# A change to a kernel

A Trainium2 kernel in raw Bass. Each change is traced through the code before it is run; then its result is given, and at the end why.

## The inputs

From the reference program:

~~~python
D_MODEL = 2048
BATCH = 1
SEQ = 512
DEPTH = 1
CTX_LEN = 256
GRID_W = 64
W_CONV = 1024
CONV_K = 3
SSM_H = 16
SSM_P = 64
W_SSM = 1024
SSM_G = W_SSM // SSM_H
W_FFT = 1024
FFT_GROUPS = 4
FFT_GW = W_FFT // FFT_GROUPS
N_BRANCH = 3
RMS_EPS = 1e-6
U_OFF = 4 * W_CONV
IN_WIDTH = 4 * W_CONV + 2 * W_SSM + 2 * W_FFT + N_BRANCH * D_MODEL
kernel_name = "hybrid_conv_s5_fnet_parallel_dit_block"
_drawn_inputs = setup_inputs
def setup_inputs(seed: int = 0) -> dict:
    key = jax.random.key(seed)
    ks = jax.random.split(key, 26)
    f32 = jnp.float32
    nrm = lambda k, shape, std: jax.random.normal(k, shape, f32) * std
    inp = {}
    inp['x'] = nrm(ks[0], (BATCH, SEQ, D_MODEL), 1.0)
    inp['c'] = nrm(ks[1], (BATCH, D_MODEL), 1.0)
    inp['ctx'] = nrm(ks[2], (BATCH, CTX_LEN, D_MODEL), 1.0)
    inp['c_ctx'] = nrm(ks[3], (D_MODEL,), 1.0)
    inp['w_ada'] = nrm(ks[4], (DEPTH, D_MODEL, 3 * D_MODEL), 0.5 * D_MODEL ** -0.5)
    inp['b_ada'] = nrm(ks[5], (DEPTH, 3 * D_MODEL), 0.01)
    inp['g_pre'] = 1.0 + nrm(ks[6], (DEPTH, D_MODEL), 0.02)
    inp['g_post'] = 1.0 + nrm(ks[7], (DEPTH, D_MODEL), 0.02)
    inp['w_in'] = nrm(ks[8], (DEPTH, D_MODEL, IN_WIDTH), D_MODEL ** -0.5)
    inp['conv_w'] = nrm(ks[9], (DEPTH, CONV_K, W_CONV), CONV_K ** -0.5)
    inp['ssm_lam_re'] = -0.5 + nrm(ks[10], (DEPTH, 2, SSM_G, SSM_P), 0.01)
    inp['ssm_lam_im'] = (math.pi * jnp.arange(SSM_P, dtype=f32)
                         + nrm(ks[11], (DEPTH, 2, SSM_G, SSM_P), 0.01))
    inp['ssm_log_dt'] = jax.random.uniform(ks[12], (DEPTH, 2, SSM_G), f32,
                                           minval=math.log(1e-3), maxval=math.log(1e-1))
    inp['ssm_b_re'] = nrm(ks[13], (DEPTH, 2, SSM_G, SSM_P, SSM_H), (2 * SSM_H) ** -0.5)
    inp['ssm_b_im'] = nrm(ks[14], (DEPTH, 2, SSM_G, SSM_P, SSM_H), (2 * SSM_H) ** -0.5)
    inp['ssm_c_re'] = nrm(ks[15], (DEPTH, 2, SSM_G, SSM_H, SSM_P), SSM_P ** -0.5)
    inp['ssm_c_im'] = nrm(ks[16], (DEPTH, 2, SSM_G, SSM_H, SSM_P), SSM_P ** -0.5)
    inp['ssm_d'] = nrm(ks[17], (DEPTH, W_SSM), 1.0)
    inp['glu_wa'] = nrm(ks[18], (DEPTH, W_SSM, W_SSM), W_SSM ** -0.5)
    inp['glu_wb'] = nrm(ks[19], (DEPTH, W_SSM, W_SSM), W_SSM ** -0.5)
    inp['fourier_w'] = nrm(ks[20], (DEPTH, W_FFT, W_FFT), W_FFT ** -0.5)
    inp['proj_a'] = nrm(ks[21], (DEPTH, W_CONV, D_MODEL), W_CONV ** -0.5)
    inp['proj_b'] = nrm(ks[22], (DEPTH, W_SSM, D_MODEL), W_SSM ** -0.5)
    inp['proj_c'] = nrm(ks[23], (DEPTH, W_FFT, D_MODEL), W_FFT ** -0.5)
    inp['w_out'] = nrm(ks[24], (DEPTH, D_MODEL, D_MODEL), D_MODEL ** -0.5)
    return inp
def setup_inputs(seed=0):
    import zlib
    import numpy as np
    out = dict(_drawn_inputs(seed))
    spreads = {}
    factors = {'ctx': 64.0,
     'c_ctx': 64.0,
     'b_ada': 4.727,
     'g_pre': 5.057,
     'g_post': 67.201,
     'ssm_lam_re': 64.0,
     'ssm_lam_im': 37.824,
     'ssm_log_dt': 44.936,
     'ssm_b_re': 55.168,
     'ssm_b_im': 54.864,
     'ssm_c_re': 54.632,
     'ssm_c_im': 52.896,
     'ssm_d': 4.103,
     'glu_wa': 3.598,
     'glu_wb': 5.848,
     'proj_b': 3.57,
     'fourier_w': 2.997,
     'proj_c': 2.998}
    for name, (base, spread) in spreads.items():
        noise = np.random.default_rng([zlib.crc32(name.encode()), seed]).standard_normal(out[name].shape)
        drawn = base * np.exp(spread * noise) if base else spread * noise
        out[name] = __import__('jax').numpy.asarray(drawn.astype(out[name].dtype))
    for name, factor in factors.items():
        out[name] = (out[name] * factor).astype(out[name].dtype)
    return out
~~~

## The kernel

This version passes the check below. Parts that the changes do not touch are left out, as marked.

~~~python
import math
import numpy as np
import concourse.bass as bass
from concourse import mybir
F32 = mybir.dt.float32
F32R = mybir.dt.float32r
I32 = mybir.dt.int32
ALU = mybir.AluOpType
ACT = mybir.ActivationFunctionType
D = 2048
T = 512
TC = 256
GRID = 64
W = 1024
H, P, G = 16, 64, 64
FG, FGW = 4, 256
EPS = 1e-6
KD, KW = D // 128, W // 128
TT, CT = T // 128, TC // 128
L = 8
NC, NX = TC // L, T // L
NQ = NC + NX
TU = TC + T
GB = 128 // H
NB = G // GB
PB = GB // 2
COL = dict(xa=0, ba=W, ca=2 * W, za=3 * W, u=4 * W, zb=5 * W, f=6 * W, zc=7 * W, gl=8 * W)
NSLOT = 4
TAB = 2 * (L + 1) * 2 * GB + 2 * 2 * GB * H
GC = 256
UNIT = 8
V_BADA, V_GPRE, V_CONV, V_C, V_CC, V_END = 0, 32, 48, 72, 88, 104
class Count:
    def __init__(self, eng, sem):
        self.eng, self.sem, self.n, self.added = eng, sem, 0, 0
    def add(self, ins):
        ins.then_inc(self.sem, 1)
        self.n = self.n + 1
        self.added += 1
        return self.n
    def wait(self, n=None):
        self.eng.wait_ge(self.sem, self.n if n is None else n)
    def link(self, ins):
        self.add(ins)
        self.wait()
def repeat(eng, n, body, counts=(), peel=0):
    starts = [c.n for c, _ in counts]
    for i in range(peel):
        body(i)
    if peel < n:
        with eng.Fori(peel, n) as i:
            for (c, per), s in zip(counts, starts):
                c.n = i * per + s
            body(i)
    for (c, per), s in zip(counts, starts):
        c.n = s + n * per
def sl(i, size):
    return bass.ds(i * size, size)
def program(nc, x, c, ctx, c_ctx, w_ada, b_ada, g_pre, g_post, w_in, conv_w, lam_re, lam_im, log_dt,
# ... lines 60 to 66 left out
    def at(name, shape, off, dt=F32):
        n = int(np.prod(shape[1:])) * 4
        assert off + n <= top, (name, off, n, top)
        return nc.alloc_sbuf_tensor_at(name, shape, dt, offset=off)
    class Region:
        def __init__(self, start):
            self.p = start
        def __call__(self, name, shape, dt=F32):
            t = at(name, shape, self.p, dt)
            self.p += int(np.prod(shape[1:])) * 4
            self.p = (self.p + 31) // 32 * 32
            return t
# ... lines 79 to 81 left out
    cs = keep("cs", [128, KD, 2])
# ... lines 83 to 87 left out
    wslot = keep("wslot", [128, NSLOT, UNIT * 128])
    hx_at = keep.p
    wlo = at("wlo", [128, NSLOT, UNIT * 128], wslot_at, F32R)
# ... lines 91 to 93 left out
    whi = keep("whi", [128, 2, UNIT * 128], F32R)
# ... lines 95 to 109 left out
    V = r("V", [128, 2, GB, L * H])
    t1 = r("t1", [128, GB * (L + 1) * H * 2])
    Cp = r("Cp", [128, 2, GB, (L + 1) * H])
    VT = r("VT", [128, 2, GB, 128])
    Z = at("Z", [128, 2, 2, PB, NQ], r.p - 2 * GB * 128 * 4)
    M = r("M", [128, GB, 128])
    Tl = r("Tl", [16, GB, 15 * H])
    U = r("U", [128, GB, NQ])
    S = r("S", [128, 2, 2, PB, NQ])
    PH = r("PH", [128, 2, 2, PB, NQ])
    X = r("X", [128, 2, PB, 2, NX])
# ... lines 121 to 153 left out
    ZN = r("ZN", [128, 7, 2, P])
# ... lines 155 to 172 left out
    gsig = r("gsig", [128, T])
    gtm1 = r("gtm1", [128, T])
    gtm2 = r("gtm2", [128, T])
# ... lines 176 to 179 left out
    ones = r("ones", [128, 128])
    pp = at("pp", [128, 2, TT, FGW], r.p)
    gwt = r("gwt", [128, 4, GC])
    gacc = r("gacc", [128, GC])
# ... lines 184 to 186 left out
    GG = r("GG", [128, D])
# ... lines 188 to 190 left out
    gate_dram = nc.dram_tensor("gate_dram", (128, D), F32, kind="Internal").ap()
    tab_dram = nc.dram_tensor("tab_dram", (128, NB * TAB), F32, kind="Internal").ap()
    fw_dram = nc.dram_tensor("fw_dram", (W, W), F32, kind="Internal").ap()
    u_dram = nc.dram_tensor("u_dram", (128, NB * TU), F32, kind="Internal").ap()
    y_dram = nc.dram_tensor("y_dram", (128, NB * T), F32, kind="Internal").ap()
    ss = nc.alloc_psum_tensor("ss", [128, 4, 512], F32)
    ac = nc.alloc_psum_tensor("ac", [128, 4, 512], F32)
    sem = nc.alloc_semaphore
    ada_in, u_out, gw_in = ([sem(f"{name}{i}") for i in range(n)]
                            for name, n in (("ada_in", 4), ("u_out", 2), ("gw_in", 4)))
    w_in_s = [sem(f"w_in{i}") for i in range(NSLOT)]
    ac_free = [sem(f"ac_free{i}") for i in range(4)]
# ... lines 203 to 211 left out
    m_in, x_done, y_ps, y_pre, ph_done, sig_done, bc2, fw_out, hc_done = map(
        sem, "m_in x_done y_ps y_pre ph_done sig_done bc2 fw_out hc_done".split())
    zeroed, y128_ps, mix_done, tab_out, tab_in, u_in, us_done, y_out, y_in = map(
        sem, "zeroed y128_ps mix_done tab_out tab_in u_in us_done y_out y_in".split())
    ht_done, hh_done, w_hi, w_lo, hit_done, hl_done, hs_done, b2_done, ba_done = map(
        sem, "ht_done hh_done w_hi w_lo hit_done hl_done hs_done b2_done ba_done".split())
    ml_done, o_free, gate_used, gate_out, a_done, m_done, ge_in, ge_th, gl_sig = map(
        sem, "ml_done o_free gate_used gate_out a_done m_done ge_in ge_th gl_sig".split())
    gl_done, pw_done, p_cp, p_ps, dft_in, zc_sig, gb_ps, gg_done, gp_in = map(
        sem, "gl_done pw_done p_cp p_ps dft_in zc_sig gb_ps gg_done gp_in".split())
# ... lines 222 to 226 left out
    def ph_merge(branch, mat):
        return (KD // 4, lambda i: [q for j in range(4) for q in
                                    win(COL["gl"] + branch * D, (i, 4, j)) + [(mat, 0, 0, (i, 4, j))]])
# ... lines 230 to 234 left out
    stream = [ph_u, ph_conv, ph_merge(0, proj_a), ph_glu, ph_merge(1, proj_b), ph_f, ph_fw, ph_merge(2, proj_c)]
    U0, A0 = [0], [0]
    ACCS = (4, 4, 8, 12, 8, 4, 8, 8)
# ... lines 238 to 240 left out
    MIX = FG
    def freed(eng, k, i, a):
        eng.wait_ge(ac_free[a % 4], i * (ACCS[k] // 4) + ((A0[k] + a) // 4 + 1
                                                         + (MIX if k >= 6 and a % 4 < 2 else 0)))
    def unit(k, i, j):
        per = len(stream[k][1](0)) if k < 8 else 8
        return i * per + (U0[k] + j), (U0[k] + j) % NSLOT, \
            i * (per * 16 // NSLOT) + ((U0[k] + j) // NSLOT + 1) * 16
# ... lines 249 to 251 left out
    def _(sp):
# ... lines 253 to 258 left out
        def ada_unit(n):
            q, k = n // 4, n % 4
            col = D + q * 512 if q < 4 else (q - 4) * 512
            if n >= 4:
                sp.wait_ge(ada_used, n - 3)
            sp.dma_start(ring[:, n % 4], w_ada[k * 512:(k + 1) * 512, col:col + 512]
                         .rearrange("(k p) c -> p k c", p=128)).then_inc(ada_in[n % 4], 16)
# ... lines 266 to 283 left out
        assert not others
        def gate_loads(br, i, j):
            if j == 0 and (br or not isinstance(i, int)):
                col = i * GC + (br * 4 - 1) * GC
                if not isinstance(col, int):
                    sp.compute_val(col * 4)
                sp.wait_ge(gate_used, i * KD + br * 4 * KD)
                sp.dma_start(gate_dram[:, bass.ds(i * GC + (br * 4 - 1) * GC, GC)], gacc[:, :]).then_inc(gate_out, 16)
            if j == 0 and br == 0 and isinstance(i, int):
                sp.wait_ge(a_done, NB)
                y_store(NB - 1)
                sp.wait_ge(y_out, 16 * L * NB)
                sp.wait_ge(y_ps, NB)
                sp.dma_start(yin[:, :], y_dram[:, :]).then_inc(y_in, 16)
            for r in range(4 * j, 4 * j + 4):
                if not isinstance(i, int):
                    sp.compute_val((i * GC + (2 * D + br * 4 * GC)) * 4)
                if br or not isinstance(i, int) or r > 3:
                    sp.wait_ge(gate_used, i * KD + (br * 4 * KD + r - 3))
                sp.dma_start(gwt[:, r % 4, :],
                             w_ada[r * 128:(r + 1) * 128, bass.ds(i * GC + (2 * D + br * 4 * GC), GC)])\
                    .then_inc(gw_in[r % 4], 16)
        def u_store(i, j):
            if not isinstance(i, int):
                sp.compute_val((i * 2 + j) * (TU * 4))
            sp.wait_ge(ac_free[2 * j], i + 1)
            sp.dma_start(u_dram[:, bass.ds((i * 2 + j) * TU, TU)], uS[:, j, :]).then_inc(u_out[j], 16)
        def tab_load(b):
            if not isinstance(b, int):
                sp.compute_val(b * (TAB * 4))
                sp.wait_ge(cp_done, b)
            sp.dma_start(tab[:, :], tab_dram[:, bass.ds(b * TAB, TAB)]).then_inc(tab_in, 16)
        def u_load(b):
            for l in range(L):
                if not isinstance(b, int):
                    sp.compute_val((b * TU + l * NQ) * 4)
                    sp.wait_ge(y_ps, b)
                    sp.wait_ge(us_done, b)
                sp.dma_start(U[H * l:H * l + H, :, :],
                             u_dram.rearrange("(g h) n -> h g n", h=H)[:, :, bass.ds(b * TU + l * NQ, NQ)])\
                    .then_inc(u_in, 16)
        def y_store(b):
            for l in range(L):
                if not isinstance(b, int):
                    sp.compute_val((b * T + l * NX) * 4)
                sp.wait_ge(y_pre, b + 1)
                sp.dma_start(y_dram.rearrange("(g h) n -> h g n", h=H)[:, :, bass.ds(b * T + l * NX, NX)],
                             ys[H * l:H * l + H, :, :]).then_inc(y_out, 16)
# ... lines 332 to 343 left out
        for k, (turns, units) in enumerate(stream):
            per = len(units(0))
            def body(i):
                if k == 1 and not (isinstance(i, int) and i == 0):
                    tab_load(i)
                for j, (mat, row, col, (ii, m, jj)) in enumerate(units(i)):
                    u = i * per + (U0[k] + j)
                    s = (U0[k] + j) % NSLOT
                    cc = (ii * m + jj) * 128 + col
                    if not isinstance(cc, int):
                        sp.compute_val(cc * 4)
                    if not isinstance(u, int) or u >= NSLOT:
                        sp.wait_ge(w_used, u - (NSLOT - 1))
                    cc = (ii * m + jj) * 128 + col
                    sp.dma_start(wslot[:, s, :].rearrange("p (k c) -> p k c", k=UNIT),
                                 mat[row:row + 1024, bass.ds(cc, 128)]
                                 .rearrange("(k p) c -> p k c", p=128)).then_inc(w_in_s[s], 16)
                    if k == 0 and j % 2 and not (isinstance(i, int) and i == 0):
                        u_store(i - 1, j // 2)
                    if k == 1 and j == 1 and isinstance(i, int) and i == 0:
                        u_store(KW // 2 - 1, 0)
                        u_store(KW // 2 - 1, 1)
                        sp.wait_ge(tab_out, 16 * TAB_STORES)
                        for q in range(2):
                            sp.wait_ge(u_out[q], 8 * NB)
                        sp.wait_ge(w_used, U0[1])
                        tab_load(0)
                        u_load(0)
                    if k == 1 and j == 3 and not (isinstance(i, int) and i == 0):
                        u_load(i)
                        y_store(i - 1)
                    if k == 5 and j == 2 and isinstance(i, int):
                        sp.wait_ge(gate_used, D // GC * KD)
                        sp.dma_start(gate_dram[:, D - GC:D], gacc[:, :]).then_inc(gate_out, 16)
                    if k in (2, 4) and j % 3 == 2:
                        gate_loads(k // 2 - 1, i, j // 3)
# ... lines 380 to 386 left out
            if k == 5:
                sp.wait_ge(fw_out, 32 * FG)
                sp.wait_ge(w_used, U0[5])
                sp.dma_start(dftw[:, :, :], dft_w.rearrange("(k p) c -> p k c", p=128)).then_inc(dft_in, 16)
                sp.dma_start(dftt[:, :, :, :], dft_t.rearrange("a (k p) c -> p a k c", p=128)).then_inc(dft_in, 16)
        for cb in range(4):
            for j in range(8):
# ... lines 394 to 398 left out
                if cb == 0 and j == 3:
                    sp.wait_ge(w_used, U0[-1])
                    sp.wait_ge(gate_out, 16 * (D // GC))
                    sp.dma_start(grow[0:1, :], g_post[0:1, :]).then_inc(gp_in, 16)
                    sp.dma_start(baro[0:1, :], b_ada[0:1, 2 * D:3 * D]).then_inc(gp_in, 16)
# ... lines 404 to 413 left out
    def _(pool):
        st = Count(pool, pool_s)
        g = nc.gpsimd
        st.link(g.memset(ident[:, :], 0.0))
        g.affine_select(out=ident[:, :], in_=ident[:, :], compare_op=ALU.not_equal, fill=1.0, base=0,
                        pattern=[[-1, 128]], channel_multiplier=1).then_inc(id_done, 1)
        pool.wait_ge(pw_tab, 6)
        for k in range(KD):
            pool.wait_ge(hh_done, k + 1)
            g.tensor_tensor(hxl[:, k, :], htmp[:, k % 3, 0:T], hxh[:, k, :].bitcast(F32), ALU.subtract)\
                .then_inc(h_done, 1)
        def lo(k, i, j):
            u, s, _ = unit(k, i, j)
            pool.wait_ge(w_hi, u + 1)
            g.tensor_tensor(wlo[:, s, :], wslot[:, s, :], whi[:, (U0[k] + j) % 2, :].bitcast(F32), ALU.subtract)\
                .then_inc(w_lo, 1)
        def conv_turn(b):
            if not (isinstance(b, int) and b == 0):
                pool.wait_ge(x_done, b)
            re, im = (PH[:, ri].rearrange("p d l q -> p (d l) q") for ri in range(2))
            n, lev = 1, 0
# ... lines 435 to 449 left out
                    lo(1, b, 2)
                if lev == 6:
                    lo(1, b, 3)
            last.then_inc(ph_done, 1)
            for j in range(4, 10):
                lo(1, b, j)
        for j in range(2):
            lo(0, 0, j)
        for i in range(KW // 2):
            for j in range(2, 6):
                lo(0, i, j)
        pool.wait_ge(w_used, U0[1])
        g.memset(PH[:, 0, :, :, 0:1].rearrange("p d l q -> p (d l) q"), 1.0)
        st.link(g.memset(PH[:, 1, :, :, 0:1].rearrange("p d l q -> p (d l) q"), 0.0))
        repeat(pool, NB, conv_turn, [(st, 13)], peel=1)
        def gate_tile(br, i, r):
            n = i * KD + (br * 4 * KD + r)
            pool.wait_ge(gw_in[r % 4], i * 64 + (br * 256 + r // 4 * 16 + 16))
            scale = cs[:, r, 0:1].to_broadcast([128, GC])
            if r == 0:
                if br or not isinstance(i, int):
                    pool.wait_ge(gate_out, i * 16 + br * 64)
                g.tensor_tensor(gacc[:, :], gwt[:, 0, :], scale, ALU.mult).then_inc(gate_used, 1)
            else:
                st.link(g.tensor_tensor(gwt[:, r % 4, :], gwt[:, r % 4, :], scale, ALU.mult))
                pool.wait_ge(gate_used, n)
                g.tensor_tensor(gacc[:, :], gacc[:, :], gwt[:, r % 4, :], ALU.add).then_inc(gate_used, 1)
        def merge_turn(k):
            def body(i):
                for j in range(4):
                    lo(k, i, 3 * j + 2)
                    lo(k, i, 3 * j + 3)
                    for r in (0, 1):
                        gate_tile(k // 2 - 1, i, 4 * j + r)
                    lo(k, i, 3 * j + 4)
                    for r in (2, 3):
                        gate_tile(k // 2 - 1, i, 4 * j + r)
            return body
        pool.wait_ge(y_ps, NB)
        pool.wait_ge(a_done, NB)
        g.memset(ones[:, :], 1.0)
        for k in range(2, 9):
            turns = stream[k][0] if k < 8 else 4
            per = len(stream[k][1](0)) if k < 8 else 8
            if k in (2, 4):
                repeat(pool, turns, merge_turn(k), [(st, KD - 1)], peel=(1 if k == 2 else 0))
            elif k < 8:
                repeat(pool, turns, lambda i: [lo(k, i, j) for j in range(2, per + 2)])
            else:
                repeat(pool, turns - 1, lambda i: [lo(k, i, j) for j in range(2, per + 2)])
                for j in range(2, per):
                    lo(k, turns - 1, j)
    @blk.tensor
    def _(pe):
        mm, tr = nc.tensor.matmul, nc.tensor.transpose
        pe.wait_ge(id_done, 1)
        pe.wait_ge(vec_in, 96)
        tr(ss[:, 0, 0:V_END], vrow[:, :], ident[0:V_END, 0:V_END])
        tr(ss[:, 1, 0:G], drow[:, :, :].rearrange("n l h -> n (l h)"), ident[0:G, 0:G]).then_inc(vec_ps, 1)
        pe.wait_ge(cs_done, 1)
        def ada_half(h):
            for q in range(4 * h, 4 * h + 4):
                if q >= 4:
                    pe.wait_ge(row_cp, q - 3)
                for k in range(4):
                    n = 4 * q + k
                    pe.wait_ge(ada_in[n % 4], 16 * (n // 4 + 1))
                    for j in range(4):
                        last = mm(ac[0:2, q % 4, :], cs[:, 4 * k + j, :], ring[:, n % 4, j, :],
                                  start=(k == 0 and j == 0), stop=(k == 3 and j == 3))
                    last.then_inc(ada_used, 1)
        def cols_half(h):
            pe.wait_ge(row_cp, 4 * h + 4)
            for k in range(KD):
                n = h * KD + k
                last = tr(ss[:, 0, 2 * n:2 * n + 2], rows[:, n * 128:(n + 1) * 128], ident[0:2, 0:2])
            last.then_inc(col_ps, 1)
# ... lines 527 to 561 left out
        def product(k, i, j, nu, a, rhs):
            bank = a % 4
            mix = MIX if k >= 6 and bank < 2 else 0
            if A0[k] + a >= 4 or not isinstance(i, int) or i:
                pe.wait_ge(ac_free[bank], i * (ACCS[k] // 4) + ((A0[k] + a) // 4 + mix))
            for v in range(nu):
                u, s, arrived = unit(k, i, j + v)
                h = (U0[k] + j + v) % 2
                pe.wait_ge(w_hi, u + 1)
                for q in range(UNIT):
                    w = whi[:, h, q * 128:(q + 1) * 128]
                    xh, xl = rhs(v * UNIT + q)
                    mm(ac[:, bank, :], w, xh, start=(v == 0 and q == 0), stop=False)
                    mm(ac[:, bank, :], w, xl, start=False, stop=False)
                pe.wait_ge(w_lo, u + 1)
                for q in range(UNIT):
                    last = mm(ac[:, bank, :], wlo[:, s, q * 128:(q + 1) * 128], rhs(v * UNIT + q)[0],
                              start=False, stop=(v == nu - 1 and q == UNIT - 1))
                last.then_inc(w_used, 1)
        def u_turn(i):
            for j in range(2):
                for a in (2 * j, 2 * j + 1):
                    n = i * 4 + a
                    if a >= 4 or not isinstance(n, int) or n >= 4:
                        pe.wait_ge(ac_free[a], i)
                for v in range(2):
                    u, s, _ = unit(0, i, 2 * j + v)
                    pe.wait_ge(w_hi, u + 1)
                    for q in range(UNIT):
                        n = v * UNIT + q
# ... lines 592 to 599 left out
                        mm(ac[:, 2 * j + 1, 0:TC], w, hcl[:, n, :], start=False, stop=False)
                    pe.wait_ge(w_lo, u + 1)
                    for q in range(UNIT):
                        n = v * UNIT + q
# ... lines 604 to 609 left out
        def conv_turn(b):
# ... lines 611 to 640 left out
            for g in range(GB):
# ... lines 642 to 644 left out
                last = mm(o, Cp[:, 1, g, 0:L * H], X[:, 1, g // 2, g % 2, :], start=False, stop=True)
            last.then_inc(y_ps, 1)
        repeat(pe, NB, conv_turn, peel=1)
        def merge(k, ready):
            def body(i):
                for j in range(4):
                    product(k, i, 3 * j, 2, 2 * j, xs_of)
                    if j == 0:
                        pe.wait_ge(*ready)
                    product(k, i, 3 * j + 2, 1, 2 * j + 1, ba_of)
            repeat(pe, KD // 4, body)
        merge(2, (hs_done, KW))
        def glu_turn(i):
            for j in range(4):
                product(3, i, 4 * j, 2, 3 * j, xs_of)
                if j == 0:
                    pe.wait_ge(b2_done, KW)
                for w in range(2):
                    product(3, i, 4 * j + 2 + w, 1, 3 * j + 1 + w, b2_of)
        repeat(pe, KW // 4, glu_turn)
        merge(4, (ba_done, KW))
        def f_turn(i):
            for j in range(4):
                product(5, i, 2 * j, 2, j, xs_of)
# ... lines 669 to 672 left out
        def channels(gr):
            if gr >= 2:
                pe.wait_ge(p_cp, gr - 1)
            pair = ss[:, gr % 2 * 2:gr % 2 * 2 + 2, :].rearrange("p b (t c) -> p (b t) c", c=FGW)
            for t in range(TT):
                for q in range(2):
                    kk = 2 * gr + q
                    last = mm(pair[:, t, :], fT[:, kk * T + t * 128:kk * T + (t + 1) * 128], dftw[:, q, :],
                              start=(q == 0), stop=(q == 1))
            last.then_inc(p_ps, 1)
        channels(0)
        for gr in range(FG):
# ... lines 685 to 691 left out
            for a in range(2):
                pe.wait_ge(ac_free[a], A0[6] // 4 + gr)
                for t in range(TT):
                    last = mm(ac[:, a, :], pp[:, gr % 2, t, a * 128:(a + 1) * 128], dftt[:, a, t, :],
                              start=(t == 0), stop=(t == TT - 1))
                last.then_inc(pw_done, 1)
        def fw_turn(i):
            for j in range(4):
                product(6, i, 3 * j, 2, 2 * j, xs_of)
                if j == 0:
                    pe.wait_ge(mix_done, 1)
                product(6, i, 3 * j + 2, 1, 2 * j + 1, b2_of)
        repeat(pe, KW // 4, fw_turn)
        merge(7, (ba_done, 2 * KW))
        for cb in range(4):
# ... lines 707 to 709 left out
            for j in range(8):
                u, s, _ = unit(8, cb, j)
                pe.wait_ge(w_hi, u + 1)
                pe.wait_ge(w_lo, u + 1)
                if cb == 0:
                    pe.wait_ge(ml_done, 2 * j + 2)
                for t in range(TT):
                    if j == 0 and cb == 0:
                        pe.wait_ge(ac_free[t], A0[8] // 4 + (MIX if t < 2 else 0))
                    if j == 0 and cb > 1:
                        pe.wait_ge(o_free, 4 * (cb - 2) + t + 1)
                    for q in range(2):
                        kk = 2 * j + q
# ... lines 723 to 742 left out
    def _(act):
        st = Count(act, act_s)
# ... lines 745 to 748 left out
        def rows_half(h):
            for q in range(4 * h, 4 * h + 4):
                act.wait_ge(ada_used, 4 * q + 4)
                cp(rows[:, q * 512:(q + 1) * 512], ac[0:2, q % 4, :]).then_inc(row_cp, 1)
# ... lines 753 to 779 left out
        def hi(k, i, j):
            u, s, arrived = unit(k, i, j)
            if k or j > 1 or not isinstance(i, int) or i:
                act.wait_ge(w_used, u - 1)
            act.wait_ge(w_in_s[s], arrived)
            cp(whi[:, (U0[k] + j) % 2, :], wslot[:, s, :]).then_inc(w_hi, 1)
        for k in range(KD):
            act.wait_ge(ht_done, k + 1)
# ... lines 788 to 792 left out
        def u_turn(i):
            for j in range(2):
                hi(0, i, 2 * j + 2)
                hi(0, i, 2 * j + 3)
                act.wait_ge(w_used, i * 4 + (2 * j + 2))
                if not (isinstance(i, int) and i == 0):
                    act.wait_ge(u_out[j], i * 16)
                places = lambda q: q.rearrange("p (c l) -> p l c", l=L)
                o = uS[:, j, :].rearrange("p (l c) -> p l c", c=NQ)
                cp(o[:, :, 0:NC], places(ac[:, 2 * j + 1, 0:TC])).then_inc(ac_free[2 * j + 1], 1)
                act.wait_ge(ac_free[2 * j + 1], i + 1)
                cp(o[:, :, NC:NQ], places(ac[:, 2 * j, :])).then_inc(ac_free[2 * j], 1)
# ... lines 805 to 866 left out
        repeat(act, NB, conv_turn, peel=1)
# ... lines 868 to 874 left out
        def merge(k):
            def body(i):
                for j in range(4):
                    hi(k, i, 3 * j + 2)
                    hi(k, i, 3 * j + 3)
                    act.wait_ge(w_used, i * 12 + (U0[k] + 3 * j + 2))
                    if j:
                        freed(act, k, i, 2 * j - 1)
                    elif not isinstance(i, int) or i:
                        freed(act, k, i - 1, 7)
                    a(gsig[:, :], ac[:, (2 * j) % 4, :], ACT.Sigmoid).then_inc(ac_free[(2 * j) % 4], 1)
                    hi(k, i, 3 * j + 4)
                    if k == 2 and j % 2:
                        act.wait_ge(ge_in, i * 2 + (j + 1) // 2)
                        a(gtm1[:, :], gtm1[:, :], ACT.Tanh, scale=math.sqrt(2.0 / math.pi)).then_inc(ge_th, 1)
            repeat(act, KD // 4, body, peel=1)
        merge(2)
        def glu_turn(i):
            for j in range(4):
                hi(3, i, 4 * j + 2)
                hi(3, i, 4 * j + 3)
                act.wait_ge(w_used, i * 16 + (U0[3] + 4 * j + 2))
                if j or not isinstance(i, int) or i:
                    act.wait_ge(gl_done, i * 4 + j)
                a(gsig[:, :], ac[:, (3 * j) % 4, :], ACT.Sigmoid).then_inc(gl_sig, 1)
                hi(3, i, 4 * j + 4)
                hi(3, i, 4 * j + 5)
                act.wait_ge(w_used, i * 16 + (U0[3] + 4 * j + 4))
                a(gtm1[:, :], ac[:, (3 * j + 2) % 4, :], ACT.Sigmoid).then_inc(ac_free[(3 * j + 2) % 4], 1)
# ... lines 904 to 908 left out
        def f_turn(i):
            for j in range(4):
                hi(5, i, 2 * j + 2)
                hi(5, i, 2 * j + 3)
                act.wait_ge(w_used, i * 8 + (U0[5] + 2 * j + 2))
                cp(fT[:, bass.ds(i * (4 * T) + j * T, T)], ac[:, j, :]).then_inc(ac_free[j], 1)
# ... lines 915 to 931 left out
        def fw_turn(i):
            for j in range(4):
                hi(6, i, 3 * j + 2)
                hi(6, i, 3 * j + 3)
                act.wait_ge(w_used, i * 12 + (U0[6] + 3 * j + 2))
                if j:
                    freed(act, 6, i, 2 * j - 2)
                elif not isinstance(i, int) or i:
                    freed(act, 6, i - 1, 6)
                a(gsig[:, :], ac[:, (2 * j) % 4, :], ACT.Sigmoid).then_inc(zc_sig, 1)
                hi(6, i, 3 * j + 4)
# ... lines 943 to 946 left out
        for cb in range(4):
# ... lines 948 to 964 left out
    def _(dve):
        st = Count(dve, dve_s)
        v = nc.vector
        tt, ts_, stt, cpy = v.tensor_tensor, v.tensor_scalar, v.scalar_tensor_tensor, v.tensor_copy
        link = st.link
# ... lines 970 to 977 left out
        MAGIC = 1.5 * 2.0 ** 23
        def nearest(o, i, scale):
            link(ts_(o, i, scale, MAGIC, ALU.mult, ALU.add))
            link(ts_(o, o, MAGIC, None, ALU.subtract))
# ... lines 982 to 1038 left out
        def square(re, im, s, t):
            link(tt(s, re, re, ALU.mult))
            link(tt(t, im, im, ALU.mult))
            link(tt(im, re, im, ALU.mult))
            link(tt(re, s, t, ALU.subtract))
            link(ts_(im, im, 2.0, None, ALU.mult))
        for _ in range(3):
# ... lines 1046 to 1080 left out
        for n in range(6):
# ... lines 1082 to 1085 left out
            tt(PWr[:, n + 1, :], PWr[:, n + 1, :], a0, ALU.subtract)
            ts_(PWi[:, n + 1, :], a1, 2.0, None, ALU.mult).then_inc(pw_tab, 1)
            dve.wait_ge(pw_tab, n + 1)
        dve.wait_ge(brw_done, 1)
# ... lines 1090 to 1093 left out
        dve.wait_ge(act_s, 6)
        ts_(small[:, 40:46], small[:, 32:38], 1.0 / D, EPS, ALU.mult, ALU.add).then_inc(var_done, 1)
        dve.wait_ge(var_done, 1)
        def rsqrt(n, rt):
            dve.wait_ge(rt_done, rt)
            s40, s46, s52 = small[:, 40:40 + n], small[:, 46:46 + n], small[:, 52:52 + n]
            link(v.reciprocal(s52, s46))
            link(tt(s46, s52, s52, ALU.mult))
            link(tt(s46, s46, s40, ALU.mult))
            link(ts_(s46, s46, -0.5, 1.5, ALU.mult, ALU.add))
            return tt(s52, s52, s46, ALU.mult)
# ... lines 1105 to 1114 left out
        def context_lo(k):
            dve.wait_ge(hh_done, k + 1)
            tt(hcl[:, k, :], htmp[:, k % 3, T:TU], hch[:, k, :].bitcast(F32), ALU.subtract).then_inc(hc_done, 1)
        for k in range(KD):
            dve.wait_ge(h_ps, k + 1)
# ... lines 1120 to 1130 left out
        def powers(dst, A, e0, n, rev, b, d, T1, T2, tmp):
            shape = [128, GB, n, H]
            cols = slice(d * 8, d * 8 + 8)
            es = slice(e0, e0 + n)
            br, bi = (A_[:, es, cols].rearrange("p e g -> p g e").unsqueeze(3).to_broadcast(shape) for A_ in A)
            o = dst.rearrange("p g (m h) -> p g m h", h=H)
            if rev:
                o, tmp = o[:, :, ::-1, :], tmp[:, :, ::-1, :]
            w1, w2 = (q.unsqueeze(2).to_broadcast(shape) for q in (T1, T2))
            tt(o, br, w1, ALU.mult)
            return tt(tmp, bi, w2, ALU.mult), o
        def conv_turn(b):
            dyn = not isinstance(b, int)
            dve.wait_ge(bc2, b + 1)
            if dyn or b:
                dve.wait_ge(k_ps, b)
                dve.wait_ge(y_ps, b)
            for d in range(2):
                tmp = t1[:, d * 1152:d * 1152 + 1024].rearrange("p (g m h) -> p g m h", g=GB, m=L)
# ... lines 1150 to 1167 left out
            dve.wait_ge(cp_done, b + 1)
            dve.wait_ge(w_used, b * 8 + (U0[1] + 4))
            freed(dve, 1, b, 0)
            tt(cv[:, :], ac[:, 1, :], xas[:, :], ALU.mult).then_inc(ac_free[1], 1)
            freed(dve, 1, b, 1)
            dve.wait_ge(u_in, b * (16 * L) + 16 * L)
# ... lines 1174 to 1205 left out
            P_, S_ = (lambda ri: g3(PH[:, ri])[:, :, w]), (lambda ri: g3(S[:, ri])[:, :, w])
# ... lines 1207 to 1226 left out
            last.then_inc(t_add, 1)
            dve.wait_ge(w_used, b * 8 + (U0[1] + 8))
            dve.wait_ge(sig_done, b + 1)
            tt(cy[:, :], cy[:, :], ac[:, 2, :], ALU.mult).then_inc(ac_free[2], 1)
            tt(sg[:, :], sg[:, :], ac[:, 3, :], ALU.mult).then_inc(ac_free[3], 1)
            freed(dve, 1, b, 2)
            freed(dve, 1, b, 3)
            tt(Abr[:, sl(b, T)], cy[:, :], sg[:, :], ALU.mult).then_inc(a_done, 1)
            dve.wait_ge(y_ps, b + 1)
            dve.wait_ge(us_done, b + 1)
            yo = ys[:, :, :].rearrange("p g c -> p (g c)")
            tt(yo, yo, ss[:, 0, :], ALU.add).then_inc(y_pre, 1)
        st.add(cpy(vcv[:, :].rearrange("p (b k) -> p k b", k=3),
                   vecs[:, V_CONV:V_CONV + 24].rearrange("p (k b) -> p k b", k=3)))
        st.wait()
        dve.wait_ge(w_used, U0[1])
        dve.wait_ge(tab_out, 16 * TAB_STORES)
        for j in range(2):
            dve.wait_ge(u_out[j], 8 * NB)
        repeat(dve, NB, conv_turn, [(st, CONV_STEPS)], peel=1)
        dve.wait_ge(a_done, NB)
        dve.wait_ge(y_pre, NB)
        dve.wait_ge(y_ps, NB)
        dve.wait_ge(m_in, 128 * NB)
        dve.wait_ge(y_out, 16 * L * NB)
        for n in range(KW):
            src = Abr[:, sl(n, T)]
            dve.wait_ge(hit_done, n + 1)
            tt(bal[:, n, :], src, hit[:, n % 4, :].bitcast(F32), ALU.subtract).then_inc(hl_done, 1)
            cpy(bah[:, n, :], src).then_inc(hs_done, 1)
        dve.wait_ge(y_in, 16)
        def split(hi, lo, src=gt[:, :]):
            link(cpy(hi, src))
            return tt(lo, src, hi.bitcast(F32), ALU.subtract)
        by_place = lambda q: q.rearrange("p (c l) -> p l c", l=L)
        def gelu_in(b):
            y = yin[:, bass.ds(b * T, T)].rearrange("p (l c) -> p l c", c=NX)
            o = by_place(gtm1[:, :])
            link(tt(o, y, y, ALU.mult))
            link(ts_(gtm1[:, :], gtm1[:, :], 0.044715, 1.0, ALU.mult, ALU.add))
            tt(o, o, y, ALU.mult).then_inc(ge_in, 1)
        def gelu_out(b):
            y = yin[:, bass.ds(b * T, T)].rearrange("p (l c) -> p l c", c=NX)
            dve.wait_ge(ge_th, b + 1)
            link(stt(by_place(gt[:, :]), by_place(gtm1[:, :]), 1.0, y, ALU.add, ALU.mult))
            link(ts_(gt[:, :], gt[:, :], 0.5, None, ALU.mult))
            o = b2nd[:, bass.ds(b, 1), :, :].rearrange("p a h t -> p (a h) t")
            split(o[:, 0, :], o[:, 1, :]).then_inc(b2_done, 1)
        def merge(k, br):
            def body(i):
                for j in range(4):
                    o = mT[:, bass.ds(i * (4 * T) + j * T, T)]
                    freed(dve, k, i, 2 * j)
                    dve.wait_ge(w_used, i * 12 + (U0[k] + 3 * j + 3))
                    free = ac_free[(2 * j + 1) % 4]
                    if br and (j or not isinstance(i, int) or i):
                        dve.wait_ge(m_done, i * 4 + (16 * (br - 1) + j))
                    tt(o if br == 0 else gtm2[:, :], ac[:, (2 * j + 1) % 4, :], gsig[:, :], ALU.mult)\
                        .then_inc(free, 1)
                    if br == 0 and j % 2:
                        gelu_in(i * 2 + j // 2)
                        gelu_out(i * 2 + j // 2)
                    if br:
                        freed(dve, k, i, 2 * j + 1)
                        tt(o if br == 1 else gt[:, :], o, gtm2[:, :], ALU.add).then_inc(m_done, 1)
                    if br == 2:
                        dve.wait_ge(m_done, i * 4 + (16 + j + 1))
                        n = bass.ds(i * 4 + j, 1)
                        split(mhi[:, n, :].rearrange("p a t -> p (a t)"),
                              mlo[:, n, :].rearrange("p a t -> p (a t)")).then_inc(ml_done, 1)
            repeat(dve, KD // 4, body, [(st, (10, 0, 4)[br])], peel=(1 if br == 1 else 0))
        merge(2, 0)
        freed(dve, 2, 3, 5)
        freed(dve, 2, 3, 7)
        def glu_turn(i):
            for j in range(4):
                za, wa, wb = ((3 * j + q) % 4 for q in range(3))
                dve.wait_ge(gl_sig, i * 4 + (j + 1))
                dve.wait_ge(w_used, i * 16 + (U0[3] + 4 * j + 4))
                tt(gtm2[:, :], ac[:, za, :], gsig[:, :], ALU.mult).then_inc(ac_free[za], 1)
                freed(dve, 3, i, 3 * j + 2)
                tt(gtm1[:, :], ac[:, wa, :], gtm1[:, :], ALU.mult).then_inc(ac_free[wa], 1)
                freed(dve, 3, i, 3 * j)
                freed(dve, 3, i, 3 * j + 1)
                tt(gt[:, :], gtm1[:, :], gtm2[:, :], ALU.mult).then_inc(gl_done, 1)
                dve.wait_ge(gl_done, i * 4 + (j + 1))
                n = bass.ds(i * 4 + j, 1)
                split(bah[:, n, :].rearrange("p a t -> p (a t)"),
                      bal[:, n, :].rearrange("p a t -> p (a t)")).then_inc(ba_done, 1)
        repeat(dve, KW // 4, glu_turn, [(st, 4)])
        merge(4, 1)
        v.memset(p128[:, :, :], 0.0)
        dve.wait_ge(dft_in, 32)
        dve.wait_ge(gate_out, 16 * (D // GC))
        v.memset(pp[:, :, :, 128:129].rearrange("p a t c -> p (a t) c"), 0.0).then_inc(zeroed, 1)
        for gr in range(FG):
            dve.wait_ge(ac_free[0], A0[6] // 4 + gr + 1)
            dve.wait_ge(pw_done, 2 * gr + 2)
            link(tt(gt[:, :], ac[:, 1, :], gsig[:, :], ALU.add))
            tt(gtm2[:, :], gsig[:, :], ac[:, 1, :], ALU.subtract).then_inc(ac_free[1], 1)
            split(b2nd[:, 2 * gr, 0, :], b2nd[:, 2 * gr, 1, :])
            dve.wait_ge(ac_free[1], A0[6] // 4 + gr + 1)
            link(split(b2nd[:, 2 * gr + 1, 0, :], b2nd[:, 2 * gr + 1, 1, :], gtm2[:, :]))
        dve.wait_ge(y128_ps, 1)
        for gr in range(FG):
            link(cpy(gt[0:1, :], ss[32 * gr:32 * gr + 1, 0, :]))
            last = split(b2nd[0:1, 2 * gr + 1, 0, :], b2nd[0:1, 2 * gr + 1, 1, :], gt[0:1, :])
            if gr < FG - 1:
                link(last)
        last.then_inc(mix_done, 1)
        def fw_turn(i):
            for j in range(4):
                zc, fw = (2 * j) % 4, (2 * j + 1) % 4
                dve.wait_ge(zc_sig, i * 4 + (j + 1))
                tt(gtm2[:, :], ac[:, zc, :], gsig[:, :], ALU.mult).then_inc(ac_free[zc], 1)
                freed(dve, 6, i, 2 * j)
                dve.wait_ge(w_used, i * 12 + (U0[6] + 3 * j + 3))
                tt(gt[:, :], ac[:, fw, :], gtm2[:, :], ALU.mult).then_inc(ac_free[fw], 1)
                freed(dve, 6, i, 2 * j + 1)
                n = bass.ds(i * 4 + j, 1)
                split(bah[:, n, :].rearrange("p a t -> p (a t)"),
                      bal[:, n, :].rearrange("p a t -> p (a t)")).then_inc(ba_done, 1)
        repeat(dve, KW // 4, fw_turn, [(st, 4)])
        merge(7, 2)
        flat = ss[:, :, :].rearrange("p q c -> p (q c)")
        dve.wait_ge(gb_ps, 1)
        cpy(GG[:, :], flat).then_inc(gg_done, 1)
        dve.wait_ge(gg_done, 1)
        dve.wait_ge(gpr_ps, 1)
        tt(GG[:, :], GG[:, :], flat, ALU.mult).then_inc(gg_done, 1)
        dve.wait_ge(gg_done, 2)
        for cb in range(4):
            for t in range(TT):
                dve.wait_ge(sq_done, 4 * cb + t + 1)
                w = slice(cb * 512, cb * 512 + 512)
                tt(Og[:, t, w], (ac, ss)[cb % 2][:, t, :], GG[:, w], ALU.mult).then_inc(o_free, 1)
        link(v.tensor_reduce(small[:, 40:44], ssq[:, :].rearrange("p (t c) -> p t c", t=TT),
                             mybir.AxisListType.X, ALU.add))
        ts_(small[:, 40:44], small[:, 40:44], 1.0 / D, EPS, ALU.mult, ALU.add).then_inc(var_done, 1)
        dve.wait_ge(var_done, 2)
        link(rsqrt(4, 2))
        dve.wait_ge(o_free, 4 * TT)
        dve.wait_ge(xr_in, 64)
        for t in range(TT):
            for h in range(2):
                o = Og[:, t, h * D // 2:(h + 1) * D // 2]
                stt(o, o, small[:, 52 + t:53 + t], xr[:, t, h * D // 2:(h + 1) * D // 2], ALU.mult, ALU.add)\
                    .then_inc(o_done, 1)
    block.__exit__(None, None, None)
EXTRAS = (5, 6, 8, 9, 11, 13, 15, 17, 19, 21)
CONV_STEPS = 9
TAB_STORES = 2 * (L + 1) + 2
NAMES = ['x', 'c', 'ctx', 'c_ctx', 'w_ada', 'b_ada', 'g_pre', 'g_post', 'w_in', 'conv_w', 'ssm_lam_re',
         'ssm_lam_im', 'ssm_log_dt', 'ssm_b_re', 'ssm_b_im', 'ssm_c_re', 'ssm_c_im', 'ssm_d', 'glu_wa', 'glu_wb',
         'fourier_w', 'proj_a', 'proj_b', 'proj_c', 'w_out']
def fourier_tables():
    k = np.arange(FGW)
    w = 2 * np.pi * (np.outer(k, k) % FGW) / FGW
    dft_w = np.concatenate([np.cos(w)[:, 0:FGW // 2 + 1], np.sin(w)[:, 1:FGW // 2]], 1) / np.sqrt(FGW)
    k = np.arange(T)
    w = 2 * np.pi * (np.outer(k, k) % T) / T
    dft_t = np.stack([np.cos(w), -np.sin(w)]) / np.sqrt(T)
    return dft_w.astype(np.float32), dft_t.astype(np.float32)
def kernel(**inputs):
# ... lines 1391 to 1398 left out
    for name, a in arrays.items():
        args.append(nc.dram_tensor(name, a.shape, mybir.dt.from_np(a.dtype), kind="ExternalInput").ap())
    args.append(nc.dram_tensor("out", (1, T, D), F32, kind="ExternalOutput").ap())
# ... lines 1402 to 1405 left out
~~~

## The check

Each version is built for the chip and then run in the instruction-level simulator with its race detector on. The run must end, and the outputs must be finite and agree with the reference within bounds. A version can fail by a data race, a semaphore race, a deadlock, NaN or inf, wrong values, a read of memory that it has not written, or a refusal by the build. The simulator fills memory that was never written with NaN and refuses most reads of bytes that still belong to an earlier tile.

## Change 1, to the kernel above

~~~diff
--- before.py
+++ after.py
@@ -462,43 +462,6 @@
         g.memset(PH[:, 0, :, :, 0:1].rearrange("p d l q -> p (d l) q"), 1.0)
         st.link(g.memset(PH[:, 1, :, :, 0:1].rearrange("p d l q -> p (d l) q"), 0.0))
         repeat(pool, NB, conv_turn, [(st, 13)], peel=1)
-        def gate_tile(br, i, r):
-            n = i * KD + (br * 4 * KD + r)
-            pool.wait_ge(gw_in[r % 4], i * 64 + (br * 256 + r // 4 * 16 + 16))
-            scale = cs[:, r, 0:1].to_broadcast([128, GC])
-            if r == 0:
-                if br or not isinstance(i, int):
-                    pool.wait_ge(gate_out, i * 16 + br * 64)
-                g.tensor_tensor(gacc[:, :], gwt[:, 0, :], scale, ALU.mult).then_inc(gate_used, 1)
-            else:
-                st.link(g.tensor_tensor(gwt[:, r % 4, :], gwt[:, r % 4, :], scale, ALU.mult))
-                pool.wait_ge(gate_used, n)
-                g.tensor_tensor(gacc[:, :], gacc[:, :], gwt[:, r % 4, :], ALU.add).then_inc(gate_used, 1)
-        def merge_turn(k):
-            def body(i):
-                for j in range(4):
-                    lo(k, i, 3 * j + 2)
-                    lo(k, i, 3 * j + 3)
-                    for r in (0, 1):
-                        gate_tile(k // 2 - 1, i, 4 * j + r)
-                    lo(k, i, 3 * j + 4)
-                    for r in (2, 3):
-                        gate_tile(k // 2 - 1, i, 4 * j + r)
-            return body
-        pool.wait_ge(y_ps, NB)
-        pool.wait_ge(a_done, NB)
-        g.memset(ones[:, :], 1.0)
-        for k in range(2, 9):
-            turns = stream[k][0] if k < 8 else 4
-            per = len(stream[k][1](0)) if k < 8 else 8
-            if k in (2, 4):
-                repeat(pool, turns, merge_turn(k), [(st, KD - 1)], peel=(1 if k == 2 else 0))
-            elif k < 8:
-                repeat(pool, turns, lambda i: [lo(k, i, j) for j in range(2, per + 2)])
-            else:
-                repeat(pool, turns - 1, lambda i: [lo(k, i, j) for j in range(2, per + 2)])
-                for j in range(2, per):
-                    lo(k, turns - 1, j)
     @blk.tensor
     def _(pe):
         mm, tr = nc.tensor.matmul, nc.tensor.transpose
@@ -1254,12 +1217,28 @@
             dve.wait_ge(hit_done, n + 1)
             tt(bal[:, n, :], src, hit[:, n % 4, :].bitcast(F32), ALU.subtract).then_inc(hl_done, 1)
             cpy(bah[:, n, :], src).then_inc(hs_done, 1)
-        dve.wait_ge(y_in, 16)
+        def lo(k, i, j):
+            u, s, _ = unit(k, i, j)
+            dve.wait_ge(w_hi, u + 1)
+            tt(wlo[:, s, :], wslot[:, s, :], whi[:, (U0[k] + j) % 2, :].bitcast(F32), ALU.subtract)\
+                .then_inc(w_lo, 1)
+        def gate_tile(br, i, r):
+            n = i * KD + (br * 4 * KD + r)
+            dve.wait_ge(gw_in[r % 4], i * 64 + (br * 256 + r // 4 * 16 + 16))
+            if r == 0:
+                if br or not isinstance(i, int):
+                    dve.wait_ge(gate_out, i * 16 + br * 64)
+                ts_(gacc[:, :], gwt[:, 0, :], cs[:, 0, 0:1], None, ALU.mult).then_inc(gate_used, 1)
+            else:
+                dve.wait_ge(gate_used, n)
+                stt(gacc[:, :], gwt[:, r % 4, :], cs[:, r, 0:1], gacc[:, :], ALU.mult, ALU.add)\
+                    .then_inc(gate_used, 1)
         def split(hi, lo, src=gt[:, :]):
             link(cpy(hi, src))
             return tt(lo, src, hi.bitcast(F32), ALU.subtract)
         by_place = lambda q: q.rearrange("p (c l) -> p l c", l=L)
         def gelu_in(b):
+            dve.wait_ge(y_in, 16)
             y = yin[:, bass.ds(b * T, T)].rearrange("p (l c) -> p l c", c=NX)
             o = by_place(gtm1[:, :])
             link(tt(o, y, y, ALU.mult))
@@ -1276,6 +1255,14 @@
             def body(i):
                 for j in range(4):
                     o = mT[:, bass.ds(i * (4 * T) + j * T, T)]
+                    lo(k, i, 3 * j + 2)
+                    if br < 2:
+                        for r in (0, 1):
+                            gate_tile(br, i, 4 * j + r)
+                    lo(k, i, 3 * j + 3)
+                    if br < 2:
+                        for r in (2, 3):
+                            gate_tile(br, i, 4 * j + r)
                     freed(dve, k, i, 2 * j)
                     dve.wait_ge(w_used, i * 12 + (U0[k] + 3 * j + 3))
                     free = ac_free[(2 * j + 1) % 4]
@@ -1283,6 +1270,7 @@
                         dve.wait_ge(m_done, i * 4 + (16 * (br - 1) + j))
                     tt(o if br == 0 else gtm2[:, :], ac[:, (2 * j + 1) % 4, :], gsig[:, :], ALU.mult)\
                         .then_inc(free, 1)
+                    lo(k, i, 3 * j + 4)
                     if br == 0 and j % 2:
                         gelu_in(i * 2 + j // 2)
                         gelu_out(i * 2 + j // 2)
@@ -1294,16 +1282,21 @@
                         n = bass.ds(i * 4 + j, 1)
                         split(mhi[:, n, :].rearrange("p a t -> p (a t)"),
                               mlo[:, n, :].rearrange("p a t -> p (a t)")).then_inc(ml_done, 1)
-            repeat(dve, KD // 4, body, [(st, (10, 0, 4)[br])], peel=(1 if br == 1 else 0))
+            repeat(dve, KD // 4, body, [(st, (10, 0, 4)[br])], peel=(1 if br < 2 else 0))
+        dve.wait_ge(w_lo, U0[2] + 2)
         merge(2, 0)
         freed(dve, 2, 3, 5)
         freed(dve, 2, 3, 7)
         def glu_turn(i):
             for j in range(4):
                 za, wa, wb = ((3 * j + q) % 4 for q in range(3))
+                lo(3, i, 4 * j + 2)
+                lo(3, i, 4 * j + 3)
                 dve.wait_ge(gl_sig, i * 4 + (j + 1))
+                tt(gtm2[:, :], ac[:, za, :], gsig[:, :], ALU.mult).then_inc(ac_free[za], 1)
+                lo(3, i, 4 * j + 4)
+                lo(3, i, 4 * j + 5)
                 dve.wait_ge(w_used, i * 16 + (U0[3] + 4 * j + 4))
-                tt(gtm2[:, :], ac[:, za, :], gsig[:, :], ALU.mult).then_inc(ac_free[za], 1)
                 freed(dve, 3, i, 3 * j + 2)
                 tt(gtm1[:, :], ac[:, wa, :], gtm1[:, :], ALU.mult).then_inc(ac_free[wa], 1)
                 freed(dve, 3, i, 3 * j)
@@ -1315,7 +1308,12 @@
                       bal[:, n, :].rearrange("p a t -> p (a t)")).then_inc(ba_done, 1)
         repeat(dve, KW // 4, glu_turn, [(st, 4)])
         merge(4, 1)
+        def f_turn(i):
+            for j in range(2, 10):
+                lo(5, i, j)
+        repeat(dve, KW // 4, f_turn)
         v.memset(p128[:, :, :], 0.0)
+        v.memset(ones[:, :], 1.0)
         dve.wait_ge(dft_in, 32)
         dve.wait_ge(gate_out, 16 * (D // GC))
         v.memset(pp[:, :, :, 128:129].rearrange("p a t c -> p (a t) c"), 0.0).then_inc(zeroed, 1)
@@ -1337,11 +1335,14 @@
         def fw_turn(i):
             for j in range(4):
                 zc, fw = (2 * j) % 4, (2 * j + 1) % 4
+                lo(6, i, 3 * j + 2)
+                lo(6, i, 3 * j + 3)
                 dve.wait_ge(zc_sig, i * 4 + (j + 1))
                 tt(gtm2[:, :], ac[:, zc, :], gsig[:, :], ALU.mult).then_inc(ac_free[zc], 1)
                 freed(dve, 6, i, 2 * j)
                 dve.wait_ge(w_used, i * 12 + (U0[6] + 3 * j + 3))
                 tt(gt[:, :], ac[:, fw, :], gtm2[:, :], ALU.mult).then_inc(ac_free[fw], 1)
+                lo(6, i, 3 * j + 4)
                 freed(dve, 6, i, 2 * j + 1)
                 n = bass.ds(i * 4 + j, 1)
                 split(bah[:, n, :].rearrange("p a t -> p (a t)"),
@@ -1349,13 +1350,18 @@
         repeat(dve, KW // 4, fw_turn, [(st, 4)])
         merge(7, 2)
         flat = ss[:, :, :].rearrange("p q c -> p (q c)")
+        for j in range(2, 8):
+            lo(8, 0, j)
         dve.wait_ge(gb_ps, 1)
         cpy(GG[:, :], flat).then_inc(gg_done, 1)
         dve.wait_ge(gg_done, 1)
+        lo(8, 0, 8)
         dve.wait_ge(gpr_ps, 1)
         tt(GG[:, :], GG[:, :], flat, ALU.mult).then_inc(gg_done, 1)
         dve.wait_ge(gg_done, 2)
         for cb in range(4):
+            for j in range(2 if cb else 9, 10 if cb < 3 else 8):
+                lo(8, cb, j)
             for t in range(TT):
                 dve.wait_ge(sq_done, 4 * cb + t + 1)
                 w = slice(cb * 512, cb * 512 + 512)
~~~

### Trace

1. The hunks, in order.
- Pool: `gate_tile`, `merge_turn`, the waits on `y_ps` and `a_done`, the `ones` memset and every `lo` for k = 2..8 are removed. This touches `gwt`, `gacc`, `wlo`, `ones`, `gate_used`, `w_lo`.
- Vector: `lo` and `gate_tile` are defined; the `y_in` wait moves into `gelu_in`.
- `merge`: `lo` at 3j+2, 3j+3, 3j+4 with gate tiles between; peel is 1 for br 0; a wait on `w_lo` precedes `merge(2, 0)`.
- `glu_turn`: four `lo`, and the `gtm2` product moves before the `w_used` wait.
- New `f_turn`; `ones` memset beside `p128`.
- `fw_turn`: three `lo`. Tail: `lo(8, ...)` around `GG` and in the cb loop.

2. Unit bases. Per-turn counts 4, 8, 12, 16, 12, 8, 12, 12 with 4, 8, 4, 2, 4, 2, 2, 4 turns give U0 = 0, 16, 80, 128, 160, 208, 224, 248, 296, ending at 328. Pool's last `lo(1, 7, 9)` is unit 16+56+9 = 81, so `w_lo` reaches 82. Merge 2 begins at `lo(2, 0, 2)`, unit 82, and ends at j = 13, unit 129. Glu covers 130..161, merge 4 162..209, `f_turn` 210..225, fw 226..249, merge 7 250..297. The tail covers 298..303, 304, 305, then 306..313, 314..321, 322..327. Nothing is missed or repeated.

3. Could `w_lo` now be met by increments from two engines in either order? `dve.wait_ge(w_lo, U0[2] + 2)` waits for 82, which is all of Pool's increments, before Vector's first. PE's wait for u+1 therefore still names unit u. This closes.

4. Is `wlo` safe to write? It sits on `wslot_at`, so `lo` is an in-place subtraction. ACT's `hi` waits `w_used` at u-1, covering unit u-4 in the slot, and the DMA arrival, then raises `w_hi`. Vector waits `w_hi` at u+1. SP reloads the slot only after `w_used`, which PE raises after its `w_lo` wait. Both inputs are SBUF at partition 0, and an F32R output from Vector already occurs in `split`. Legal and ordered.

5. Does Vector's serial order in `merge` form a cycle? Take j = 0, i = 0, k = 2. `lo` of 82 needs `hi` of 82, hence `w_used` 81: PE unit 80, already low-split by Pool. `lo` of 83 needs `w_used` 82, unit 81, also split. ACT's sigmoid follows these `hi` calls. Vector then waits `w_used` 83, unit 82, whose `lo` is issued. After the product it does `lo` of 84, whose `hi` needs just `w_used` 83. Only then comes tanh for odd j, which ACT places after `hi(3j+4)`. A middle trip repeats this with bank frees from trip j-1. At the last trip (j = 3, i = 3), `lo` reaches units 128 and 129; their `hi` calls need `w_used` 127 and 128. The first is covered by unit 126, and the second by unit 127... that assignment needs correction.

6. Correction: for turn 3, index 11 is unit 80+36+11 = 127. `hi` of 128 waits 127, covered through unit 126; `hi` of 129 waits 128, covered by unit 127. Unit 127's `lo` is the trip's first. No cycle.

7. Gate tiles against SP. At index 3j+2 SP first issues that weight load, then gate loads waiting up to `gate_used` 4j within the turn. Vector finished 4j tiles in the preceding trip. Tile r waits the slot's arrival: r = 0..3 at 16, r = 4..7 at 32, turn 1 from 80, branch 1 from 272; four loads per slot per turn match. Tile 0 of turn 1 waits `gate_out` 16; SP waits `gate_used` 16, stores, then loads. Branch 1 turn 0 waits 64, four stores. At k = 5, j = 2 SP waits `gate_used` 128 after issuing loads 208..210; Vector's last tiles need only unit 208. This closes.

8. Gate arithmetic: `stt` computes gwt*cs + gacc. `wait_ge(gate_used, n)` separates each accumulation from its predecessor, which matters because the Trainium skill, "VectorE: DVE Perf Modes", warns that the drain does not make a same-engine read-after-write safe. Tile 0 overwrites only after `gate_out`. `cs[:, r, 0:1]` is a [128, 1] FP32 pointer scalar, and the other operands are SBUF. The removed `st.link` had per-turn count KD-1 on Pool only; Vector's count of 10 (two times 2+2+1) still holds in the peeled turn and loop.

9. Was the early `y_in` wait protecting something else? Vector reads `yin` only in `gelu_in` and `gelu_out`, and the wait precedes both. The waits on `y_out`, `y_ps`, `a_done` and `y_pre` still stand before the first `gacc` write, so Pool's removed waits are replaced.

10. Glu order. The earlier `gtm2` product reads bank za after `gl_sig`, itself after ACT waited for the bank's two units. PE may then write wa and wb, different banks modulo 4, and its next use of za waits `ac_free`. `lo(4j+4)` needs unit 4j+2 used, whose bank was freed in trip j-1, and `lo(4j+5)` needs 4j+3, also freed. The old reader of `gtm2` precedes a `gl_done` wait. No hazard.

11. `f_turn`. `lo(5, 1, 9)` is unit 225; ACT supplies its `hi` in the same f turn and PE needs no Vector evacuation there, since ACT frees the banks. `dft_in` and `zeroed` come later. PE's mix work does not use these `lo`. In fw, `lo(3j+4)` follows the wait showing unit 3j+2 used, which is what `hi(3j+4)` needs.

12. `ones` is now written on Vector between `p128` and `pp`. The printed allocation puts `pp` after `ones`, with `gwt` and `gacc` sharing with `pp`. The following memset raises `zeroed`, and the Trainium skill states that Vector's queue is strict FIFO. `mix_done` and `ml_done` come later still, and PE waits for both before the final product. No printed PE line reads `ones` earlier.

13. Tail. `lo(8, 0, 7)` needs unit index 5 used; index 8 needs index 6; index 9 needs index 7, awaited after `gg_done` 2. For cb = 1, `lo` through index 9 needs all cb 1 units, with no `o_free` wait there. For cb = 2, PE needs the first four `o_free`, already given at cb = 0. Where PE places the `gb_ps` and `gpr_ps` products, and where ACT places its squares among the `hi` calls, is left out; the printed order has no cycle.

14. Weighing: every printed wait is met by an earlier-enabled increment, and the numerics only fuse a multiply and an add. The riskiest new access is the in-place `wlo` write on Vector, closed by `dve.wait_ge(w_hi, u + 1)` and the handover wait on 82. The residual risk is a cycle in the unprinted tail. The forecast is a pass.

Verdict before the run: it passes the check (chance of passing: 84 in 100).

### Result

The version passed the check. It also gave the right result on a Trainium2 chip.

## Why change 1 passed

A near version failed with a data race:

~~~text
RaceCondition: Single-core race (core 0)
READ(ones_135) without proper synchronization with prior op WRITE(ones_135) which is Pool instruction #444, but this READ is only synchronized with Pool instructions through #443.
Prior Instruction I-1946 :  PL Memset wait:S[a_done]>=8 out=[dt.float32@ones_135_set:[[128, 128], [1, 128]]] mode=Const constant=1065353216 
Current Instruction I-5806 :  PE Matmult wait:S[gp_in]>=48 out=[dt.float32@ss_set:[[2048, 128], [1, 512]]] in=[dt.float32@gpart_142_set:[[2048, 128], [1, 512]], dt.float32@ones_135_set:[[128, 128], [1, 128]]] start_tensor_calc=True stop_tensor_calc=False tile_size=(128, 128) tile_position=(0, 0) 
~~~

From that version to this one:

~~~diff
--- before.py
+++ after.py
@@ -463,7 +463,4 @@
         st.link(g.memset(PH[:, 1, :, :, 0:1].rearrange("p d l q -> p (d l) q"), 0.0))
         repeat(pool, NB, conv_turn, [(st, 13)], peel=1)
-        pool.wait_ge(y_ps, NB)
-        pool.wait_ge(a_done, NB)
-        g.memset(ones[:, :], 1.0)
     @blk.tensor
     def _(pe):
@@ -1317,4 +1314,5 @@
         repeat(dve, KW // 4, f_turn)
         v.memset(p128[:, :, :], 0.0)
+        v.memset(ones[:, :], 1.0)
         dve.wait_ge(dft_in, 32)
         dve.wait_ge(gate_out, 16 * (D // GC))
~~~

The easiest thing to break was `ones`. Originally Pool wrote it with a bare `g.memset(ones[:, :], 1.0)`. The Pool `lo` calls that followed raised `w_lo`, and PE waits for those values, so PE's later read was ordered.

With `lo` on Vector, that memset becomes Pool's last instruction in the near version and carries no increment. The message says this: the PE Matmult I-5806 reads `ones_135`, written by Pool instruction #444 (I-1946), but is synchronized with Pool only through #443. Its shown wait, `S[gp_in]>=48`, concerns other data.

This version writes `v.memset(ones[:, :], 1.0)` on Vector. Later Vector instructions raise `zeroed`, `mix_done`, `w_lo` and `ml_done`. PE waits `pe.wait_ge(mix_done, 1)` in `fw_turn`, before the tail. The Trainium skill gives Vector a strict FIFO queue. The deciding rule, from the message and the code, is that a write counts as ordered if its engine raises, on it or on a later compute instruction, a value the reader has waited for.

The other moved work holds: `dve.wait_ge(w_lo, U0[2] + 2)` waits for all 82 Pool increments before Vector's first, and `gate_used` orders the `gacc` chain.

The trace in hindsight. The forecast was right. Step 12 decided it: it found the later Vector increments and PE's waits. It did not say why the old Pool memset lost its cover, and step 14 ranked `wlo` as riskier.

Step 5 is false where it ends "that assignment needs correction". `hi` of 129 waits for `w_used` 128, which completing unit 127 supplies, as step 5 had already said; step 6 only repeats it. The unit ranges, gate counts and the link count of 10 recount correctly.

Steps 12 and 13 rest partly on left-out lines, namely PE's products on `ones` and ACT's tail order. The pass settles the doubt about a cycle in the tail.

To carry over. When work moves off an engine, list the bare writes left behind and check that the engine still raises, on each one or on a later compute instruction, a semaphore value that the reader waits for.
